# A change to a kernel

A Trainium2 kernel in Tile. Each change is traced through the code before it is run; then its result is given, and at the end why.

## The inputs

From the reference program:

~~~python
D_MODEL = 1024
BATCH = 1
SEQ = 1024
DEPTH = 1
DEC_BATCH = 8
DEC_SEQ = 8
PAST_LEN = 8192
PAGE_SIZE = 128
N_MIXERS = 4
G = D_MODEL // N_MIXERS
N_BLOCKS = 10
D_IN = N_BLOCKS * G
SC_WIDTH = 3
POOL_WINDOWS = (2, 4, 8, 16)
N_POOL = len(POOL_WINDOWS)
POOL_CH = G // N_POOL
POOL_BUF = max(POOL_WINDOWS) - 1
HGRN_HEADS = 4
HGRN_DK = G // HGRN_HEADS
HGRN_DV = G // HGRN_HEADS
HGRN_CHUNK = 64
CONF_WIDTH = 31
D_FF = -(-8 * D_MODEL // (3 * 256)) * 256
EPS = 1e-6
F_MIN = 1e-20
kernel_name = 'hybrid_shortconv_pool_hgrn2_conformer_step'
_drawn_inputs = setup_inputs
def setup_inputs(seed: int = 0) -> dict:
    key = jax.random.key(seed)
    ks = jax.random.split(key, 32)
    def nrm(k, shape, s):
        return jax.random.normal(k, shape, jnp.float32) * s
    def gain(k, shape):
        return 1.0 + 0.05 * jax.random.normal(k, shape, jnp.float32)
    return {
        'x_prompt': nrm(ks[0], (BATCH, SEQ, D_MODEL), 1.0),
        'x_sample': nrm(ks[1], (DEC_BATCH, DEC_SEQ, D_MODEL), 1.0),
        'state_conv': nrm(ks[2], (DEC_BATCH, DEPTH, SC_WIDTH - 1, G), 1.0),
        'state_pool': nrm(ks[3], (DEC_BATCH, DEPTH, POOL_BUF, G), 1.0),
        'state_hgrn': nrm(ks[4], (DEC_BATCH, DEPTH, HGRN_HEADS, HGRN_DK, HGRN_DV), 0.5),
        'state_conf': nrm(ks[5], (DEC_BATCH, DEPTH, CONF_WIDTH - 1, G), 0.5),
        'norm_mix_pre': gain(ks[6], (DEPTH, D_MODEL)),
        'norm_mix_post': gain(ks[7], (DEPTH, D_MODEL)),
        'w_in': nrm(ks[8], (DEPTH, D_MODEL, D_IN), D_MODEL ** -0.5),
        'conv_w': nrm(ks[9], (DEPTH, SC_WIDTH, G), SC_WIDTH ** -0.5),
        'pool_w': nrm(ks[10], (DEPTH, N_POOL, POOL_CH, POOL_CH), POOL_CH ** -0.5),
        'pool_scale': gain(ks[11], (DEPTH, G)),
        'hgrn_lb': nrm(ks[12], (DEPTH, G), 0.5),
        'hgrn_norm': gain(ks[13], (DEPTH, G)),
        'conf_dw': nrm(ks[14], (DEPTH, CONF_WIDTH, G), CONF_WIDTH ** -0.5),
        'conf_b': nrm(ks[15], (DEPTH, G), 0.02),
        'conf_ln_g': gain(ks[16], (DEPTH, G)),
        'conf_ln_b': nrm(ks[17], (DEPTH, G), 0.02),
        'w_out': nrm(ks[18], (DEPTH, N_MIXERS * G, D_MODEL), (N_MIXERS * G) ** -0.5),
        'norm_ffn_pre': gain(ks[19], (DEPTH, D_MODEL)),
        'norm_ffn_post': gain(ks[20], (DEPTH, D_MODEL)),
        'w_gate': nrm(ks[21], (DEPTH, D_MODEL, D_FF), D_MODEL ** -0.5),
        'w_up': nrm(ks[22], (DEPTH, D_MODEL, D_FF), D_MODEL ** -0.5),
        'w_down': nrm(ks[23], (DEPTH, D_FF, D_MODEL), D_FF ** -0.5),
    }
def setup_inputs(seed=0):
    import zlib
    import numpy as np
    out = dict(_drawn_inputs(seed))
    spreads = {}
    factors = {'hgrn_norm': 3.449, 'conf_b': 4.77, 'conf_ln_g': 2.777, 'conf_ln_b': 8.0}
    for name, (base, spread) in spreads.items():
        noise = np.random.default_rng([zlib.crc32(name.encode()), seed]).standard_normal(out[name].shape)
        drawn = base * np.exp(spread * noise) if base else spread * noise
        out[name] = __import__('jax').numpy.asarray(drawn.astype(out[name].dtype))
    for name, factor in factors.items():
        out[name] = (out[name] * factor).astype(out[name].dtype)
    return out
~~~

## The kernel

This version passes the check below. Parts that the changes do not touch are left out, as marked.

~~~python
from contextlib import ExitStack
from itertools import islice
import numpy as np
import concourse.bass as bass
import concourse.tile as tile
from concourse import mybir
F32 = mybir.dt.float32
F32R = mybir.dt.float32r
I32 = mybir.dt.int32
U32 = mybir.dt.uint32
AF = mybir.ActivationFunctionType
ALU = mybir.AluOpType
AX = mybir.AxisListType
PSUM = bass.MemoryType.PSUM
P = 128
SEQ = 1024
NB, TB = 8, 8
NT = SEQ + NB * TB
D = 1024
KT = D // P
G = 256
NF = 22
EPS = 1e-6
F_MIN = 1e-20
CH = [(0, 256), (256, 384), (640, 448)]
NG = SEQ // P
GRP = [(i * P, P) for i in range(NG)] + [(SEQ, NB * TB)]
GO = [i * P for i in range(NG)] + [NT - P]
PW = 272
NPAIR = 8
HG = [range(16, 19), range(19, 22)]
DC = [(0, 448), (448, 384), (832, 256)]
PIECES = (0, 544, 272, 816)
BIG = float(2.0 ** 33)
MAGIC = 0x5F3759DF
_PAR = [("g_mix", 8), ("g_mixpost", 8), ("g_ffn", 8), ("g_ffnpost", 8), ("conv_w", 6), ("pool_scale", 2),
# ... lines 37 to 41 left out
NPAR = _o
C_ID, C_HO, C_INV, C_SEL, C_IC, C_BM = 0, 128, 130, 132, 134, 166
NCON = 174
def body(ctx, tc, xT, win, wout, wgu, wdn, par, con, msk, poolw, s_conv, s_pool, s_hgrn, s_conf,
         yT, o_conv_p, o_pool_p, o_hgrn_p, o_conf_p, o_conv_s, o_pool_s, o_hgrn_s, o_conf_s, hd, hx):
    nc = tc.nc
    V, S, PE, GP, SY = nc.vector, nc.scalar, nc.tensor, nc.gpsimd, nc.sync
    cnt = [0]
    def T(pool, shape, tag, dt=F32, bufs=None):
        cnt[0] += 1
        kw = {} if bufs is None else {"bufs": bufs}
        return pool.tile(shape, dt, tag=tag, name=f"{tag}_{cnt[0]}", **kw)
    def TT(out, a, b, op=ALU.mult, eng=None):
        (eng or V).tensor_tensor(out, a, b, op)
    def TS(out, a, s1, s2, op0=ALU.mult, op1=ALU.add, eng=None):
        (eng or V).tensor_scalar(out=out, in0=a, scalar1=s1, scalar2=s2, op0=op0, op1=op1)
    def STT(out, a, s, b, op0=ALU.mult, op1=ALU.add, eng=None):
        (eng or V).scalar_tensor_tensor(out=out, in0=a, scalar=s, in1=b, op0=op0, op1=op1)
    def f32(ap):
        return ap.bitcast(F32)
    ph1, ph12 = ExitStack(), ExitStack()
    const = ctx.enter_context(tc.tile_pool(name="const", bufs=1, side="right"))
    xp = ctx.enter_context(tc.tile_pool(name="xp", bufs=1, side="right"))
    wp = ctx.enter_context(tc.tile_pool(name="wp", bufs=4, reuse_waits="tile"))
    mp = ph1.enter_context(tc.tile_pool(name="mp", bufs=1))
    yp = ph1.enter_context(tc.tile_pool(name="yp", bufs=1))
# ... lines 68 to 73 left out
    def pc(name, i):
        return prm[:, PCOL[name] + i:PCOL[name] + i + 1]
# ... lines 76 to 79 left out
    XH = [T(xp, [P, NT], f"xh{k}", F32R) for k in range(KT)]
    XL = [T(xp, [P, NT], f"xl{k}", F32R) for k in range(KT)]
    def rsqrt_steps(src, shape, scale, tag):
        def t(i, dt=F32):
            return T(const, shape, f"rs_{tag}{i}", dt)
# ... lines 85 to 97 left out
    def rsqrt(*args):
        for y in rsqrt_steps(*args):
            pass
        return y
    def rsqrt_pow(src, shape, scale, tag):
        m, y = T(const, shape, f"rs_{tag}m"), T(const, shape, f"rs_{tag}y")
        TS(m, src, scale, EPS)
        GP.tensor_tensor(y, m, mhalf[:, :1].to_broadcast(shape), ALU.pow)
        return y
    def load_w(src, kt=4):
        raw = T(wp, [P, 4 * P], "raw").rearrange("p (k c) -> p k c", c=P)
        SY.dma_start(raw, src)
        return raw
    def split_w(raw, hl):
        S.copy(hl[:, 0], raw)
        TT(hl[:, 1], raw, f32(hl[:, 0]), ALU.subtract)
    def mm_part(ps, hls, k, c):
        hl, kk, (o, n) = hls[k // 4], k % 4, CH[c]
        for wi, X in ((0, XH), (0, XL), (1, XH)):
            PE.matmul(ps[c][:, :n], hl[:, wi, kk], X[k][:, o:o + n], start=k == 0 and wi == 0 and X is XH,
                      stop=k == KT - 1 and wi == 1)
    mmp = ph12.enter_context(tc.tile_pool(name="mm", bufs=6, space=PSUM))
    smp = ph12.enter_context(tc.tile_pool(name="sm", bufs=2, space=PSUM))
    def sm():
        return T(smp, [P, 512], "sm")
    def mm3():
        return [T(mmp, [P, 512], "mm") for _ in CH]
    def ht(n=NT):
        return T(mp, [P, 16 + SEQ + NB * 24], "h", bufs=6)[:, :n]
    def zt(shape=None):
        return T(mp, shape or [P, NT], "z", bufs=2)
    def ut(n):
        return T(mp, [P, n], "u", bufs=2)
    ys = [T(yp, [P, NT], f"y{k}") for k in range(KT)]
    e = T(const, [P, 2], "lbe")
    mx = T(const, [P, 2], "lbm")
    V.tensor_copy(mx, prm[:, PCOL["lb"]:PCOL["lb"] + 2])
    TT(e, prm[:, PCOL["lb"]:PCOL["lb"] + 2], mx, ALU.subtract)
    S.activation(e, e, AF.Exp)
    V.reciprocal(mx, e)
    TT(e, e, mx)
    low = T(const, [P, 2], "low")
    oml = T(const, [P, 2], "oml")
    TT(low, e, e, ALU.subtract)
    TS(oml, low, -1.0, 1.0)
    def bcast(ps, col, n, off=0):
        PE.transpose(ps[:, off:off + n], col[:n].to_broadcast([n, P]), ident[:n, :n])
    wraw, wq = {}, {}
    def load_unit(n):
        wraw[n] = [load_w(win[n][:, h * 4:h * 4 + 4]) for h in range(2)]
    def prep_unit(n):
        if n not in wraw:
            load_unit(n)
        wq[n] = []
        for raw in wraw.pop(n):
            hl = T(wp, [P, 2, 4 * P], "wop", F32R).rearrange("p w (k c) -> p w k c", c=P)
            split_w(raw, hl)
            wq[n].append(hl)
    UNITS = (12, 10, 8, 18, 16, 13, 19, 11, 9, 17, 4, 2, 6, 0, 5, 3, 7, 1, 14, 15)
    U0, U1, U2, U3 = UNITS[:4]
    def load_half(n, h):
        wraw.setdefault(n, []).append(load_w(win[n][:, h * 4:h * 4 + 4]))
    def load_x(k, *cols):
        for o, n in cols or [(0, NT)]:
            SY.dma_start(ys[k][:, o:o + n], xT[k * P:(k + 1) * P, o:o + n])
    load_half(U0, 0)
    load_x(0, CH[0], (CH[1][0], NT - CH[1][0]))
    load_x(1)
    load_half(U0, 1)
    load_x(2)
    load_half(U1, 0)
    load_x(3)
    SY.dma_start(cst, con)
    load_x(4)
    load_half(U1, 1)
    for k in range(5, KT):
        load_x(k)
    load_unit(U2)
    SY.dma_start(taps, par[:, NPAR:])
    def split_x(k, scale, parts):
        for o, n in parts:
            if scale is None:
                S.copy(XH[k][:, o:o + n], ys[k][:, o:o + n])
                TT(XL[k][:, o:o + n], ys[k][:, o:o + n], f32(XH[k][:, o:o + n]), ALU.subtract)
            else:
                S.activation(XH[k][:, o:o + n], ys[k][:, o:o + n], AF.Copy, scale=scale)
                STT(XL[k][:, o:o + n], ys[k][:, o:o + n], scale, f32(XH[k][:, o:o + n]), ALU.mult, ALU.subtract)
    def mm_unit(n, *ks):
        for k in ks:
            for c in range(len(CH)):
                mm_part(pu[n], wq[n], k, c)
    def banks():
        return [T(mmp, [P, 512], "mm") for _ in CH]
    def prep_half(n, h):
        hl = T(wp, [P, 2, 4 * P], "wop", F32R).rearrange("p w (k c) -> p w k c", c=P)
        split_w(wraw[n][h], hl)
        wq.setdefault(n, []).append(hl)
    pu = {}
    HF, HQ, zv = {}, {}, []
    with tc.manual_schedule(engines={mybir.EngineType.Activation, mybir.EngineType.DVE, mybir.EngineType.PE}):
        sq = {}
        pu[U0], pu[U1] = banks(), banks()
        def square(k):
            sq[k] = ht(NT)
            S.activation(sq[k], ys[k], AF.Square)
            if k:
                TT(sq[0], sq[0], sq[k], ALU.add)
        prep_half(U0, 0)
        for k in range(KT):
            split_x(k, pc("g_mix", k), CH if k == 0 else [(0, NT)])
            if k == 1:
                prep_half(U0, 1)
            if k in (2, 5):
                prep_half(U1, k // 5)
            if k >= 1:
                square(k - 1)
            mm_unit(U0, k)
            if k >= 3:
                mm_unit(U1, k - 3)
        square(KT - 1)
        zv.append(zt())
        for c, (o, n) in enumerate(CH):
            S.copy(zv[0][:, o:o + n], pu[U0][c][:, :n])
        st = sm()
        V.memset(st[64:, 8:9], 1.0)
        for i, (go, gn) in enumerate(GRP):
            PE.matmul(st[:gn, i:i + 1], sq[0][:, go:go + gn], ones[:, :1], start=True, stop=True, skip_group_check=True)
        mm_unit(U1, 5)
        for r0 in rsqrt_steps(st[:, :9], [P, 9], 1.0 / D, "x"):
            pass
        prep_half(U2, 0)
        prep_half(U2, 1)
        load_unit(U3)
        mm_unit(U1, 6)
        pu[U2] = banks()
        rb0 = ht(NT)
        for c, (o, n) in enumerate(CH):
            ps = sm()
            for i, (go, gn) in enumerate(GRP):
                if o <= go < o + n:
                    bcast(ps, r0[:, i:i + 1], gn, go - o)
            S.copy(rb0[:, o:o + n], ps[:, :n])
            if c == 1:
                mm_unit(U1, 7)
        mm_unit(U2, *range(KT))
        def scale_x(k):
            if k >= 6:
                S.activation(XH[k], ys[k], AF.Copy, scale=pc("g_mix", k))
            else:
                STT(ys[k], ys[k], pc("g_mix", k), rb0, ALU.mult, ALU.mult)
                S.copy(XH[k], ys[k])
        def low_x(k):
            if k >= 6:
                STT(XL[k], ys[k], pc("g_mix", k), f32(XH[k]), ALU.mult, ALU.subtract)
            else:
                TT(XL[k], ys[k], f32(XH[k]), ALU.subtract)
        def evac_r(n):
            t = ht()
            for c, (o, w) in enumerate(CH):
                TT(t[:, o:o + w], pu[n][c][:, :w], rb0[:, o:o + w])
            return t
        for k in (6, 7):
            TT(ys[k], ys[k], rb0, eng=GP)
        for k in range(KT):
            scale_x(k)
            if k >= 1:
                low_x(k - 1)
            if k in (1, 2):
                prep_half(U3, k - 1)
            if k == 3:
                HF[0] = evac_r(U1)
            if k == 6:
                HQ[0] = evac_r(U2)
        low_x(KT - 1)
        S.activation(HF[0], HF[0], AF.Sigmoid)
        S.activation(HQ[0], HQ[0], AF.Silu)
    MM = 0.1135
    first, crit, bulk, due = [], [], [], []
    state = {"budget": 0.0, "tiny": 0}
    def fill(work, blocked):
        for g in list(work):
            if g not in blocked:
                try:
                    cost = next(g)
                except StopIteration:
                    next(w for w in (first, crit, bulk) if g in w).remove(g)
                    continue
                if cost is not None:
                    return cost
                blocked.append(g)
        return None
    def hook(budget):
        state["budget"] += budget
        for cost, fn in due:
            fn()
            state["budget"] -= cost
        due.clear()
        blocked = []
        while state["budget"] > 0:
            cost = fill(first + crit, blocked)
            if cost is None:
                cost = fill(bulk, blocked)
                if cost is None:
                    break
            elif cost < 0:
                state["tiny"] += 1
                if state["tiny"] % 3 == 0:
                    cost -= fill(bulk, blocked) or 0.0
            state["budget"] -= abs(cost)
        state["budget"] = min(state["budget"], 0.0)
    def drive(products):
        for n in products:
            hook(n * MM)
    def until(ready):
        for _ in range(10000):
            if ready():
                return
            hook(1.0)
        raise RuntimeError("no progress")
    free = {"h": 4, "z": 1, "u": 2, "sm": 2, "mm": 6, "v": 1, "attn": 1}
    def take(**want):
        while any(free[r] < n for r, n in want.items()):
            yield None
        give(**{r: -n for r, n in want.items()})
    def give(**got):
        for r, n in got.items():
            free[r] += n
    def pe(cost):
        state["budget"] += cost
    def chain(*gens):
        for g in gens:
            yield from g
    def run(gen):
        for _ in gen:
            pass
    done = set()
    def after(name):
        while name not in done:
            yield None
    def wait(n=1):
        for _ in range(n):
            yield None
    SP = 3
    def stats_rstd(sq, scale, tag, rhs=None, w=1):
        yield from take(sm=1)
        st = sm()
        for i, go in enumerate(GO):
            PE.matmul(st[:, i * w:(i + 1) * w], sq[:, go:go + P], ones[:, :1] if rhs is None else rhs,
                      start=True, stop=True, skip_group_check=True)
            pe(0.22)
            if i % SP == SP - 1:
                yield None
        yield from wait(1)
        held = True
        for r in rsqrt_steps(st[:, :9 * w], [P, 9 * w], scale, tag):
            if held:
                give(sm=1)
                held = False
            yield -0.2
        yield from wait(1)
        return r
    mk = T(mp, [P, P + 3 * 64], "mk", U32)
    SY.dma_start(mk, msk)
    MSK = {1: mk[:, 0:P], 4: mk[:, P:P + 64], 8: mk[:, P + 64:P + 128], 16: mk[:, P + 128:P + 192]}
    pw = T(mp, [P, 2, P], "pw")
    SY.dma_start(pw, poolw)
    attn = T(mp, [P, NG + 1, 2, P], "attn")
    GP.memset(attn, 0.0)
    qz = [T(mp, [P, 2, 256], f"qz{i}") for i in range(2)]
    for t in qz:
        GP.memset(t, 0.0)
    sbd = [T(mp, [P, P], f"sbd{i}") for i in range(3)]
    for t in sbd:
        GP.memset(t, 0.0)
    def pchunks(ps):
        return [((o, min(n, SEQ - o)), ps[c][:, :min(n, SEQ - o)]) for c, (o, n) in enumerate(CH)]
    def sample(ps):
        o, n = CH[-1]
        return ps[-1][:, SEQ - o:n].rearrange("p (b t) -> p b t", t=8)
    def evac(ps, out, func=AF.Copy):
        for c, (o, n) in enumerate(CH):
            S.activation(out[:, o:o + n], ps[c][:, :n], func)
    LW = 1
    sg, uu = {}, {}
    US = 30 + SEQ
    OFF = 10
    def d_gate(j, ps):
        yield from take(z=1)
        sg[j] = zt()
        evac(ps, sg[j], AF.Sigmoid)
        give(mm=3)
    def d_val(j, ps):
        yield from take(u=1)
# ... lines 391 to 402 left out
        TT(us[:, :, 30:38], sample(ps), g[:, SEQ:].rearrange("p (b t) -> p b t", t=8))
        give(mm=3, z=1)
        SY.dma_start(o_conf_p[j], u[:, SEQ:US])
        SY.dma_start(o_conf_s[j], us[:, :, 8:38])
# ... lines 407 to 449 left out
        give(u=1)
# ... lines 451 to 454 left out
        yield from take(h=2)
# ... lines 456 to 473 left out
        give(h=2)
# ... lines 475 to 490 left out
    def a_u(j, ps):
        yield from take(z=1)
        zu[j] = zt()
        evac(ps, zu[j])
        give(mm=3)
    def a_c(j, ps):
        yield from after(("acc", 0))
        while j not in zu:
            yield from wait(LW)
        yield from take(u=1)
# ... lines 501 to 509 left out
        TT(cs[:, :, 2:10], sample(ps), z[:, SEQ:].rearrange("p (b t) -> p b t", t=8))
        give(mm=3, z=1)
        SY.dma_start(o_conv_p[j], cu[:, SEQ:SEQ + 2])
        SY.dma_start(o_conv_s[j], cs[:, :, 8:10])
# ... lines 514 to 525 left out
        give(u=1)
        done.add(("conv a", j))
    def a_b(j, ps):
        yield from after(("conv a", j))
        for c, (o, n) in enumerate(CH):
            TT(ys[j][:, o:o + n], ps[c][:, :n], ys[j][:, o:o + n])
            yield 0.5
        give(mm=3)
        done.add(("y", j))
    BW = 16 + SEQ + NB * 24
    def b_p(j, ps):
        yield from take(u=1)
# ... lines 538 to 544 left out
        S.copy(s[:, :, 16:24], sample(ps))
        give(mm=3)
        SY.dma_start(o_pool_p[j], p[:, SEQ + 1:SEQ + 16])
        SY.dma_start(o_pool_s[j], s[:, :, 9:24])
        bulk.insert(0, b_pool(j, p, s))
    def b_pool(j, p, s):
        yield from after(("acc", j))
        yield from wait(2 * LW)
        yield from take(h=2)
# ... lines 554 to 557 left out
        tiles = [ht(BW) for _ in range(2)]
        for i in range(steps):
            nxt = tiles[i % 2]
            lo = 2 * sh - 1
            if i < steps - 1:
                TT(nxt[:, lo:], cur[:, lo:], cur[:, lo - sh:BW - sh], ALU.add)
            else:
                STT(nxt[:, lo:], cur[:, lo - sh:BW - sh], sel, cur[:, lo:])
            cur, sh = nxt, 2 * sh
            yield 1.4
        pool = tiles[steps % 2][:, :NT]
# ... lines 569 to 575 left out
        give(u=1, h=1)
# ... lines 577 to 586 left out
        give(h=1)
        done.add(("y", 2 + j))
    HV = {}
    def c_f(j, ps):
        yield from take(h=1)
        f = ht()
        evac(ps, f, AF.Sigmoid)
        give(mm=3)
        HF[j] = f
    def c_q(j, ps):
        yield from take(h=1)
        q = ht()
        evac(ps, q, AF.Silu)
        give(mm=3)
        HQ[j] = q
        crit.append(hgrn(j))
    def c_v(j, ps):
        if ps is None:
            z = zv[0]
        else:
            yield from take(z=1)
            z = zt()
            evac(ps, z)
            give(mm=3)
        yield from wait(2 * LW)
        yield from take(v=1)
# ... lines 613 to 629 left out
        give(z=1)
        HV[j] = v
        done.add(("v", j))
    HEADS = (slice(0, 64), slice(64, 128))
    def hgrn(j):
# ... lines 635 to 637 left out
        yield from take(h=1)
# ... lines 639 to 646 left out
        for hf, (o, n) in enumerate(((0, 512), (512, NT - 512))):
# ... lines 648 to 660 left out
            yield 1.1
            STT(bv[:, :, 0], kh[:, :, 0], 1.0 / BIG, fh[:, :, 1], ALU.mult, ALU.mult)
            TS(bv[:, :, 1], kh[:, :, 1], 1.0 / BIG, 0.0)
            STT(bv[:, :, 3], bv[:, :, 3], 1.0 / BIG, bv[:, :, 2], ALU.mult, ALU.mult)
            TT(bv[:, :, 3], bv[:, :, 3], kh[:, :, 3])
            STT(bv[:, :, 2], bv[:, :, 2], 1.0 / BIG, kh[:, :, 2], ALU.mult, ALU.mult)
            yield 1.2
            yield from wait(LW)
            if not hf:
                yield from take(attn=1)
            yield from take(sm=2)
            pss = [sm(), sm()]
            for g in range(4):
                for h, hs in enumerate(HEADS):
                    PE.matmul(pss[h][:, g * P:(g + 1) * P], kb[hs, g * P:(g + 1) * P], qa[hs, g * P:(g + 1) * P],
                              start=True, stop=True, skip_group_check=True)
                    pe(0.3)
            yield from wait(LW)
            for h in range(2):
                V.copy_predicated(attn[:, hf * 4:hf * 4 + 4, h], MSK[1].unsqueeze(1).to_broadcast([P, 4, P]),
                                  pss[h].rearrange("p (g t) -> p g t", t=P))
                yield 0.7
            give(sm=2)
            if hf:
                yield from take(sm=2)
                pss = [sm(), sm()]
                for h, hs in enumerate(HEADS):
                    PE.matmul(pss[h][:64, :64], kb[hs, 512:], qa[hs, 512:], start=True, stop=True)
                yield from wait(LW)
                for h in range(2):
                    V.copy_predicated(attn[:64, NG, h, :64], MSK[1][:64, :64], pss[h][:64, :64])
                give(sm=2)
                yield 0.3
            give(h=1)
        yield from take(h=1)
        t2 = ht(NT // 2).rearrange("p (b r) -> p b r", r=2)
        f2, q2, k2 = (t.rearrange("p (b r) -> p b r", r=2) for t in (f, q, kk))
        TT(t2, f2[:, :, 0].rearrange("p (b r) -> p b r", r=2), f2[:, :, 1].rearrange("p (b r) -> p b r", r=2))
        yield 0.6
        TT(q, q, f)
        yield 1.2
        TT(q2[:, :, 1], q2[:, :, 1], f2[:, :, 0])
        yield 0.6
        TT(qv[:, :, 2:4], qv[:, :, 2:4], t2[:, :, 0:1].to_broadcast([P, NT // 4, 2]))
        qb, kb_ = ({b: t[:, :NT if b == 4 else SEQ].rearrange("p (m two r) -> p m two r", two=2, r=b)
                    for b in (4, 8, 16, 32, 64)} for t in (q, kk))
        def spread_q(b):
            per = P // (2 * b)
            for hf in range(2):
                for h, hs in enumerate(HEADS):
                    S.copy(qz[hf][hs, h].rearrange("p (m r) -> p m r", r=b),
                           qb[b][hs, hf * 4 * per:(hf + 1) * 4 * per, 1, :])
        spread_q(4)
        yield 0.6
        TT(k2[:, :, 0], k2[:, :, 0], f2[:, :, 1])
        yield 0.6
        TT(kv[:, :, 0:2], kv[:, :, 0:2], t2[:, :, 1:2].to_broadcast([P, NT // 4, 2]))
        yield 0.6
        tots = {4: T(mp, [P, NT // 4], "tot4")}
        TT(tots[4], t2[:, :, 0], t2[:, :, 1])
        give(h=2)
        yield 0.4
        yield from wait(LW)
        for b in (4, 8, 16, 32, 64):
            n = NT if b == 4 else SEQ
            nblk = n // (2 * b)
            per = P // (2 * b)
            rows = P - b if b >= 16 else P
            pss = []
            for hf in range(2):
                yield from take(sm=1)
                ps = sm()
                pss.append(ps)
                for g in range(4):
                    o = (hf * 4 + g) * P
                    PE.matmul(ps[:rows, g * P:(g + 1) * P], kk[:, o:o + rows], qz[hf][:, :, g * 64:(g + 1) * 64],
                              start=True, stop=True, skip_group_check=True)
                    pe(0.22)
            yield from wait(LW)
            for hf, ps in enumerate(pss):
                ab = attn[:, hf * 4:hf * 4 + 4].rearrange("p g h (i two r) -> p (g h) i two r", i=per, two=2, r=b)
                pb = ps.rearrange("p (g i r) -> p g i r", i=per, r=b)
                if b < 16:
                    V.copy_predicated(
                        ab[:, :, :, 1, :],
                        MSK[b].rearrange("p (i r) -> p i r", r=b).unsqueeze(1).to_broadcast([P, NG, per, b]), pb)
                    yield 0.6
                else:
                    for i in range(per):
                        S.copy(ab[i * 2 * b:i * 2 * b + b, :, i, 1, :], pb[i * 2 * b:i * 2 * b + b, :, i, :])
            give(sm=2)
            if b == 4:
                yield from take(sm=2)
                pss = [sm(), sm()]
                for h, hs in enumerate(HEADS):
                    PE.matmul(pss[h][:64, :32], kk[hs, SEQ:], qb[4][hs, SEQ // 8:, 1, :], start=True, stop=True)
                yield from wait(LW)
                for h in range(2):
                    V.copy_predicated(
                        attn[:64, NG, h, :64].rearrange("p (i two r) -> p i two r", two=2, r=4)[:, :, 1, :],
                        MSK[4][:64, :32].rearrange("p (i r) -> p i r", r=4),
                        pss[h][:64, :32].rearrange("p (i r) -> p i r", r=4))
                give(sm=2)
                yield 0.2
            tv = tots[b][:, :2 * nblk].rearrange("p (m two) -> p m two", two=2)
            qr, kl = qb[b][:, :, 1, :], kb_[b][:, :, 0, :]
            TT(qr, qr, tv[:, :, 0:1].to_broadcast([P, nblk, b]))
            if b < 64:
                spread_q(2 * b)
            yield 0.6
            TT(kl, kl, tv[:, :, 1:2].to_broadcast([P, nblk, b]))
            yield 0.6
            tots[2 * b] = T(mp, [P, nblk], f"tot{2 * b}")
            TT(tots[2 * b], tv[:, :, 0], tv[:, :, 1])
            yield 0.2
            yield from wait(LW)
        yield from after(("v", j))
        v = HV[j]
        o_sb, sqo = q, kk
        s0 = T(mp, [P, 8, P], "s0")
        SY.dma_start(s0, s_hgrn[j])
        def k_token(g, tp):
            go, gn = GRP[g]
            PE.transpose(tp[:gn], kk[:, go:go + gn], ident)
            pe(0.11)
        def k_evac(g, tp):
            gn = GRP[g][1]
            kt = T(mp, [P, P], "khat", bufs=2)
            S.copy(kt[:gn], tp[:gn])
            return kt
        yield from take(sm=1)
# ... lines 792 to 794 left out
        give(sm=1)
        yield from wait(LW)
        for g in range(9):
# ... lines 798 to 800 left out
            op, up, tp = (ps[:, i * P:(i + 1) * P] for i in range(3))
            if g < 8:
                PE.matmul(up, kt[:gn], v[:gn, g], start=True, stop=True, skip_group_check=True)
                k_token(g + 1, tp)
                pe(0.22)
            for h, hs in enumerate(HEADS):
                PE.matmul(op[hs, :gn], v[:gn, g, hs], attn[:gn, g, h, :gn], start=True, stop=g == 0,
                          skip_group_check=True)
                pe(0.22)
            if g == 8:
                for b in range(NB):
                    PE.matmul(op[:, b * 8:(b + 1) * 8], s0[:, b], q[:, SEQ + b * 8:SEQ + (b + 1) * 8],
                              start=False, stop=True, skip_group_check=True)
                    pe(0.2)
                    if b % SP == SP - 1:
                        yield None
                give(attn=1)
            elif g > 0:
                PE.matmul(op[:, :gn], sbd[g % 3], q[:, go:go + gn], start=False, stop=True, skip_group_check=True)
                pe(0.22)
            yield from wait(LW)
            S.copy(o_sb[:, go:go + gn], op[:, :gn])
            S.activation(sqo[:, go:go + gn], op[:, :gn], AF.Square)
            if g < 8:
                nkt = k_evac(g + 1, tp)
                nx = sbd[(g + 1) % 3]
                for h, hs in enumerate(HEADS):
                    if g == 0:
                        V.tensor_copy(nx[hs, hs], up[hs, hs])
                    else:
                        STT(nx[hs, hs], sbd[g % 3][hs, hs], tots[128][hs, g:g + 1], up[hs, hs])
                give(sm=1)
                kt = nkt
                if g == 7:
                    for hs in HEADS:
                        SY.dma_start(o_hgrn_p[j][hs], nx[hs, hs])
                yield 0.4
            else:
                give(sm=1)
                yield from take(z=1)
                vx = zt([64, 2, 8, 64])
                for h, hs in enumerate(HEADS):
                    TT(vx[:, h], v[:64, 8, hs].unsqueeze(1).to_broadcast([64, 8, 64]),
                       cst[:64, C_BM:C_BM + 8].unsqueeze(2).to_broadcast([64, 8, 64]))
                    yield 0.6
                yield from wait(LW)
                yield from take(sm=1)
                up = sm()
                for h, hs in enumerate(HEADS):
                    PE.matmul(up[hs, :], kt[:64, hs], vx[:, h].rearrange("p b d -> p (b d)"), start=True, stop=True,
                              skip_group_check=True)
                    pe(0.9)
                give(v=1)
                for hs in HEADS:
                    TT(s0[hs, :, hs], s0[hs, :, hs], tots[8][hs, SEQ // 8:].unsqueeze(2).to_broadcast([64, 8, 64]))
                yield 1.2
                for hs in HEADS:
                    TT(s0[hs, :, hs], s0[hs, :, hs], up[hs].rearrange("p (b d) -> p b d", d=64), ALU.add)
                give(sm=1, z=1)
                for hs in HEADS:
                    SY.dma_start(o_hgrn_s[j][hs], s0[hs, :, hs])
                yield 0.6
        r = yield from stats_rstd(sqo, 1.0 / 64, "hd", rhs=headones, w=2)
        give(h=1)
        yield from take(z=1)
        rx = zt([P, 18, 64])
        S.copy(rx, r.unsqueeze(2).to_broadcast([P, 18, 64]))
        rx = rx.rearrange("p (g h) d -> p g (h d)", h=2)
        yield from wait(2 * LW)
        for c, (o, n) in enumerate(CH):
            yield from take(sm=1)
            ps = sm()
            for i, go in enumerate(GO):
                if o <= go < o + n:
                    PE.transpose(ps[:, go - o:go - o + P], rx[:, i], ident)
                    pe(0.11)
            yield from wait(LW)
            STT(ys[4 + j][:, o:o + n], o_sb[:, o:o + n], pc("hnorm", j), ps[:, :n], ALU.mult, ALU.mult)
            give(sm=1)
            yield 0.5
        give(z=1, h=1)
        done.add(("hgrn", j))
    def c_g(j, ps):
        yield from take(z=1)
        z = zt()
        evac(ps, z, AF.Silu)
        give(mm=3)
        yield from after(("hgrn", j))
        yield from wait(LW)
        for c, (o, n) in enumerate(CH):
            TT(ys[4 + j][:, o:o + n], ys[4 + j][:, o:o + n], z[:, o:o + n])
            yield 0.5
        give(z=1)
        done.add(("y", 4 + j))
    HANDLERS = {18: (d_gate, 0), 19: (d_gate, 1), 16: (d_val, 0), 17: (d_val, 1), 10: (c_f, 0), 11: (c_f, 1),
                12: (c_v, 0), 13: (c_v, 1), 8: (c_q, 0), 9: (c_q, 1), 14: (c_g, 0), 15: (c_g, 1),
                4: (a_u, 0), 5: (a_u, 1), 2: (a_c, 0), 3: (a_c, 1), 0: (a_b, 0), 1: (a_b, 1), 6: (b_p, 0), 7: (b_p, 1)}
    korder = (6, 7, 2, 3, 0, 1, 4, 5)
    reached = [0]
    def prep_steps(n):
        for raw in wraw.pop(n):
            hl = T(wp, [P, 2, 4 * P], "wop", F32R).rearrange("p w (k c) -> p w k c", c=P)
            split_w(raw, hl)
            wq.setdefault(n, []).append(hl)
            yield 0.6
    def unit(n, ps):
        order = korder if n == UNITS[-1] else range(KT)
        for k in order:
            hl, kk = wq[n][k // 4], k % 4
            for wi, X in ((0, XH), (0, XL), (1, XH)):
                for c, (o, w) in enumerate(CH):
                    PE.matmul(ps[c][:, :w], hl[:, wi, kk], X[k][:, o:o + w], start=k == order[0] and wi == 0 and X is XH,
                              stop=k == order[-1] and wi == 1)
                if wi == 1:
                    reached[0] += n == UNITS[-1]
                if wi == 1 or X is XH:
                    yield 8 if wi else 4
    turns = {"wop": 0, "raw": 0}
    WO = []
    rawp = [(wp, 4)]
    def wop(pools):
        pool, bufs = pools[turns["wop"] % len(pools)]
        turns["wop"] += len(pools) > 1
        return T(pool, [P, 2, 4 * P], "wop", F32R, bufs=bufs)
    def raw2k():
        pool, bufs = rawp[turns["raw"] % len(rawp)]
        turns["raw"] += 1
        return T(pool, [P, 2 * PW if bufs == 3 else 4 * P], "raw", bufs=bufs)[:, :4 * P]
    def split2k(raw, hl):
        S.copy(hl[:, 0], raw)
        TT(hl[:, 1], raw, f32(hl[:, 0]), ALU.subtract)
    def out_steps(pools):
        n = len(WO)
        WO.append([wop(pools) for h in range(2)])
        raws = [raw2k() for h in range(2)]
        for h in range(2):
            SY.dma_start(raws[h].rearrange("p (k c) -> p k c", c=P), wout[n][:, h * 4:h * 4 + 4])
        for h in (1, 0):
            yield 0.6
            split2k(raws[h], WO[n][h])
    def prep_out(pools):
        for _ in out_steps(pools):
            pass
    def put_y():
        for i, k in enumerate(korder):
            while reached[0] <= i:
                yield None
            yield from after(("y", k))
            for o, n in ([(0, NT)] if k != korder[-1] else [(o, PW) for o in PIECES]):
                S.copy(XH[k][:, o:o + n], ys[k][:, o:o + n])
                if n == NT:
                    yield None
                TT(XL[k][:, o:o + n], ys[k][:, o:o + n], f32(XH[k][:, o:o + n]), ALU.subtract)
                yield n * 0.0011
    with tc.manual_schedule(engines={mybir.EngineType.PE, mybir.EngineType.DVE}):
        for i, n in enumerate(UNITS):
            handler, j = HANDLERS[n]
            nxt = UNITS[i + 1] if i + 1 < len(UNITS) else None
            if n in pu:
                if n == U2:
                    first.append(c_v(0, None))
                    crit.append(hgrn(0))
                continue
            until(lambda: n in wq and len(wq[n]) == 2 and free["mm"] >= 3)
            give(mm=-3)
            ps = mm3()
            if nxt is not None:
                load_unit(nxt)
                first.append(chain(wait(3), prep_steps(nxt)))
            else:
                bulk.insert(0, chain(out_steps([(wp, 4)]), put_y()))
            if n == U3:
                state["budget"] = -12.0
            drive(unit(n, ps))
            del wq[n]
            first.append(handler(j, ps))
        bulk.insert(0, out_steps([(wp, 4)]))
        until(lambda: not first and not crit and not bulk)
    ph1.close()
    ph12.close()
    psp = ctx.enter_context(tc.tile_pool(name="psp", bufs=8, space=PSUM, reuse_waits="tile"))
    def bank():
        return T(psp, [P, 512], "p")
    phm, phw, ph3a = (ExitStack() for _ in range(3))
    px = ctx.enter_context(tc.tile_pool(name="px", bufs=9, side="right", reuse_waits="tile"))
    pm = phm.enter_context(tc.tile_pool(name="pm", bufs=1, side="right", reuse_waits="tile"))
    wqa = ctx.enter_context(tc.tile_pool(name="wqa", bufs=1, reuse_waits="tile"))
    wqb = phw.enter_context(tc.tile_pool(name="wqb", bufs=1, reuse_waits="tile"))
    WOPS = [(wqa, 6)] * 2 + [(wp, 4)] * 4 + [(wqa, 6)] * 4
    LAG = 2
    def stats(sq, n, st=None, last=True):
        gr = [min(a, n - P) for a in range(0, n, P)]
        first = st is None
        if first:
            st = bank()
        for i, a in enumerate(gr):
            PE.matmul(st[:, i:i + 1], sq[:, a:a + P], ones[:, :1], start=first and i == 0, stop=last, skip_group_check=True)
        return st, gr
    def spread(r, gr):
        ps = bank()
        for i, a in enumerate(gr):
            bcast(ps, r[:, i:i + 1], P, a)
        return ps
    def wide(ap):
        return ap.unsqueeze(1).to_broadcast([P, 4, PW])
    X2 = {}
    xTk = xT.rearrange("(k p) t -> p k t", p=P)
    x1k = yT.rearrange("(k p) t -> p k t", p=P)
    HALF = (slice(0, 4), slice(4, 8))
    def project(q):
        o = PIECES[q]
        m, acc = M[q], A[q]
        group = 3 if q == 0 else 1
        order = (5, 6, 7, 0, 1, 2, 3, 4) if q == 3 else range(KT)
        for n0 in range(0, KT, group):
            nts = [order[i] for i in range(n0, min(n0 + group, KT))]
            ps = {nt: bank() for nt in nts}
            for part in ((korder[:-1], korder[-1:]) if group > 1 else (korder[:4], korder[4:])):
                for nt in nts:
                    while len(WO) < min(nt + 3, KT):
                        prep_out([(wqa if len(WO) < 5 else wqb, 6)])
                    for k in part:
                        for wi, X in ((0, XH), (0, XL), (1, XH)):
                            kk = (k % 4) * P
                            PE.matmul(ps[nt][:, :PW], WO[nt][k // 4][:, wi, kk:kk + P], X[k][:, o:o + PW],
                                      start=k == korder[0] and wi == 0 and X is XH, stop=k == korder[-1] and wi == 1)
                    if part[-1] == korder[-1]:
# ... lines 1028 to 1037 left out
    def norm(sq, n, tag):
        st, gr = stats(sq, n)
        yield None
        for r in rsqrt_steps(st[:, :len(gr)], [P, len(gr)], 1.0 / D, tag):
            yield -0.2
        for _ in range(LAG):
            yield None
        rb = spread(r, gr)
        yield None
        return rb
# ... lines 1048 to 1094 left out
    TOP = {}
# ... lines 1096 to 1099 left out
        tiles = X2.pop(2 * pr) + X2.pop(2 * pr + 1)
# ... lines 1101 to 1111 left out
    TT_ = {}
    def split_t(pr):
        tiles = TT_[pr]
        for name, t in (("t2", tiles[3]), ("t3", tiles[2]), ("t4", tiles[1])):
            hi = T(tpp, [P, 4, PW], f"{name}_{pr}", F32R)
            S.copy(hi, t)
            lo = T(px, [P, 4, PW], "x", F32R)
            TT(lo, t, f32(hi), ALU.subtract)
            TOP[name, pr] = hi, lo
            yield 1.2
    def put_t1(pr):
        o = PIECES[2 * pr + 1]
        for k in range(4):
            S.copy(XH[k][:, o:o + PW], T1[pr][:, k])
            TT(XL[k][:, o:o + PW], T1[pr][:, k], f32(XH[k][:, o:o + PW]), ALU.subtract)
            yield 0.36
    def load_hidden(i):
        blk = [raw2k() for _ in range(4)]
        for b in range(4):
            SY.dma_start(blk[b], wgu[i][:, b])
        return blk
    def prep_plain(i, pool, raws=None):
        if raws is None:
            raws = load_hidden(i)
            for _ in range(4):
                yield None
        hid[i] = [wop([pool]) for _ in range(4)]
        for raw, hl in zip(raws, hid[i]):
            split2k(raw, hl)
            yield 0.6
# ... lines 1142 to 1176 left out
    PL = (16, 17, 18)
    NPL = len(PL)
    M, A = [{} for _ in range(4)], [[] for _ in range(4)]
# ... lines 1180 to 1195 left out
                    def post(ps=ps[1], g0=g0, o=o):
                        hst = T(pm, [P, PW], "sqa", bufs=2)
                        TT(hst, ps[:, :PW], g0)
                        SY.dma_start(hd[i][:, o:o + PW], hst)
# ... lines 1200 to 1212 left out
    for _ in range(6):
        next(prep[0], None)
        state["budget"] -= 0.6
        drive(islice(pj, 1))
    crit[:] = [chain(*prep), res[0], res[1], res[3], res[2]]
    for i in range(NPL):
        run(prep[i])
# ... lines 1220 to 1224 left out
    run(res[2])
    drive(chain(plain(PL[0], 2), plain(PL[1], 2)))
    run(chain(*crit))
    del crit[:]
    bulk.append(combos(1))
    drive(plain(PL[0], 3))
    run(chain(*bulk))
    del bulk[:]
    phw.close()
    tpp = ctx.enter_context(tc.tile_pool(name="tpp", bufs=1, reuse_waits="tile"))
    gate = [True]
    bulk += [split_t(0), put_t1(0), split_t(1)]
    drive(chain(plain(PL[2], 2), plain(PL[1], 3)))
    bulk.insert(1, prep_hidden(0, gate))
    drive(plain(PL[2], 3))
    gate[0] = False
    bulk.append(put_t1(1))
    run(chain(*bulk))
    for cost, fn in due:
        fn()
# ... lines 1245 to 1247 left out
    w4 = ctx.enter_context(tc.tile_pool(name="w4", bufs=1, reuse_waits="tile"))
    w3 = ph3a.enter_context(tc.tile_pool(name="w3", bufs=1, reuse_waits="tile"))
    def xop(name, pr):
        if name in ("t2", "t3", "t4"):
            return lambda kk, w: TOP[name, pr][w][:, kk]
        off, half = {"b11": (0, 0), "b21": (4, 0), "b22": (4, 1), "t1": (0, 1)}[name]
        o = PIECES[2 * pr + half]
        return lambda kk, w: (XH, XL)[w][off + kk][:, o:o + PW]
    OPS = ("b11", "t2", "t1", "b21", "t3", "b22", "t4")
    quads = {}
    def strassen(i, pr):
# ... lines 1259 to 1261 left out
        else:
            if i % 2 == 0:
                quads[pr] = T(px, [P, 4, PW], "x")
            hst = quads[pr][:, 2 * (i % 2):2 * (i % 2) + 2]
        def prod(ps, wop, name, first):
            x = xop(name, pr)
            for kk in range(4):
                for wi, xi in ((0, 0), (0, 1), (1, 0)):
                    PE.matmul(ps[:, :PW], wop[:, wi, kk * P:(kk + 1) * P], x(kk, xi),
                              start=first and kk == 0 and wi == 0 and xi == 0, stop=kk == 3 and wi == 1,
                              skip_group_check=True)
        def buf(tag):
            return T(w3, [P, PW], tag, bufs=2)
# ... lines 1275 to 1324 left out
    def put_split(t, to):
        hi = T(w3, [P, PW], "hi", F32R, bufs=3)
        S.copy(hi, t)
        TT(t.bitcast(F32R), t, f32(hi), ALU.subtract)
        for dst, src in zip(to, (f32(hi), t)):
            SY.dma_start(dst, src)
    def together(*gens):
        for _ in zip(*gens):
            for _ in range(2):
                if later:
                    later.pop(0)()
# ... lines 1336 to 1338 left out
    XS = [f"x{'hl'[i % 2]}{i // 2}" for i in range(2 * KT)]
    room = [None] * 4 + list(range(8)) + [None] * 3 + list(range(8, 16))
    def take():
        i = room.pop(0)
        t = T(px, [P, 4, PW], "x", F32R).rearrange("p a b -> p (a b)") if i is None else T(xp, [P, NT], XS[i], F32R)
        return i, t
    def start_wd(g, j):
        ks = HG[g]
        raw = raw2k()[:, :len(ks) * P]
        SY.dma_start(raw.rearrange("p (k c) -> p k c", c=P), wdn[j][:, ks[0]:ks[-1] + 1])
        return raw
    def split_wd(g, raw, pool=None):
        hl = wop([pool] if pool else WOPS)[:, :, :len(HG[g]) * P]
        split2k(raw, hl)
        return hl
    def load_wd(g, j, pool=None):
        return split_wd(g, start_wd(g, j), pool)
    def down(ps, g, wd, c, more=False, first=True):
        o, n = DC[c]
        for kk, k in enumerate(HG[g]):
            for wi, xi in ((0, 0), (0, 1), (1, 0)):
                PE.matmul(ps[:, :n], wd[:, wi, kk * P:(kk + 1) * P], hops[k][xi][:, o:o + n],
                          start=first and kk == 0 and wi == 0 and xi == 0,
                          stop=not more and k == HG[g][-1] and wi == 1)
    NL = 0
    NQ = KT // 2
    NGP = NPAIR // 2
    xop2 = {}
    class Stream:
        def __init__(self, items, ahead):
            self.items, self.raws, self.ahead = list(items), [], ahead
        def start(self):
            while self.items and len(self.raws) < self.ahead:
                begin, work = self.items.pop(0)
                self.raws.append((begin(), work))
        def step(self, n=1):
            for _ in range(n):
                self.start()
                if self.raws:
                    raw, work = self.raws.pop(0)
                    work(raw)
                    self.start()
# ... lines 1381 to 1383 left out
        def begin():
            if g:
                return None
            raw = T(w4, [P, 2 * PW], "raw", bufs=3).rearrange("p (q c) -> p q c", c=PW)
            SY.dma_start(raw, src[:, :2 * PW].rearrange("p (q c) -> p q c", c=PW))
            return raw
        def work(raw):
            i, t = take()
            if g:
                if mark:
                    TT(gate1, mark[0], mark[0], ALU.add, eng=GP)
                GP.dma_start(t, src.bitcast(F32R))
            t = t.rearrange("p (w q c) -> p w q c", w=2, q=2)
            if not g:
                S.copy(t[:, 0], raw)
                TT(t[:, 1], raw, f32(t[:, 0]), ALU.subtract, eng=V if e % 2 else GP)
            xop2[p, name] = t, i
# ... lines 1401 to 1404 left out
            def begin():
                raw = T(w4, [P, 2 * PW], "raw", bufs=3)[:, :n]
                SY.dma_start(raw, hd[k][:, o:o + n])
                return raw
            def work(raw):
                if c == 0:
                    hops[k] = [take()[1] for _ in range(2)]
                hi, lo = (h[:, o:o + n] for h in hops[k])
                S.copy(hi, raw)
                TT(lo, raw, f32(hi), ALU.subtract, eng=GP)
# ... lines 1415 to 1418 left out
    def load_ws(g, j):
        raws = [raw2k() for _ in range(2)]
        for raw, jj in zip(raws, (j, j + NQ)):
            SY.dma_start(raw.rearrange("p (k c) -> p k c", c=P), wdn[jj][:, 4 * g:4 * g + 4])
        return raws
# ... lines 1424 to 1447 left out
        at = {"b11": (ha, 0, 2), "b21": (ha, 1, 2), "t1": (h1, 0, 1), "t2": (h1, 2, 1), "t4": (hc, 0, 1), "t3": (h2, 0, 2),
              "b22": (h2, 1, 2)}
        out.update({n: [[h[:, w, (b + q * d) * P:(b + q * d + 1) * P] for q in range(2)] for w in range(2)]
                    for n, (h, b, d) in at.items()})
    def down2(g, j, pr, ws, accp):
        a, b, c = bank(), bank(), bank()
        oa, ob = PIECES[2 * pr], PIECES[2 * pr + 1]
        def prod(ps, name, first):
            for q in range(2):
                x = xop2[2 * g + q, name][0]
                for wi, xi in ((0, 0), (0, 1), (1, 0)):
                    PE.matmul(ps[:, :PW], ws[name][wi][q], x[:, xi, pr], start=first and q == 0 and wi == 0 and xi == 0,
                              stop=q == 1 and wi == 1, skip_group_check=True)
        def add(jj, o, ps):
            y = acc[jj][:, o:o + PW]
            TT(y, ps[:, :PW], y, ALU.add)
# ... lines 1464 to 1468 left out
        else:
            TT(y, a[:, :PW], y, ALU.add)
        for ps, name, first, jj, o in ((b, "t2", True, j, ob), (c, "t1", True, j + NQ, ob), (a, "b21", False, j, oa),
                                       (b, "t3", False, j + NQ, ob), (c, "b22", False, j, ob), (b, "t4", False, j + NQ, oa)):
            prod(ps, name, first)
            yield
            y = acc[jj][:, o:o + PW]
# ... lines 1476 to 1480 left out
    def add_p1(jj, q, eng=None):
        for pr in range(2):
            y = acc[jj][:, PIECES[2 * pr + q]:PIECES[2 * pr + q] + PW]
            TT(y, accp[pr][:, jj % NQ], y, ALU.add, eng=eng)
# ... lines 1485 to 1511 left out
    hp = ctx.enter_context(tc.tile_pool(name="hp", bufs=1, reuse_waits="tile"))
# ... lines 1513 to 1516 left out
    rawp.append((hq.enter_context(tc.tile_pool(name="hq", bufs=1, reuse_waits="tile")), 3))
# ... lines 1518 to 1549 left out
    hf = ctx.enter_context(tc.tile_pool(name="hf", bufs=1, reuse_waits="tile"))
# ... lines 1551 to 1574 left out
    with tc.manual_schedule(engines={mybir.EngineType.Activation, mybir.EngineType.DVE, mybir.EngineType.PE, mybir.EngineType.Pool}):
# ... lines 1576 to 1579 left out
        def ahead(i):
            if 0 < i < len(steps):
                c, j = steps[i]
                wds[c, NL, j] = load_wd(NL, j, (hf, 1) if i % 3 == 1 else (wqa, 6))
                if c == 0:
                    wds[NL + 1, j] = load_wd(NL + 1, j, (wp, 4) if j < 4 else (wqa, 6))
# ... lines 1586 to 1588 left out
        for i, (c, j) in enumerate(steps):
# ... lines 1590 to 1601 left out
            down(ps, NL, wds[c, NL, j], c, more=True)
            down(ps, NL + 1, wds[NL + 1, j], c, first=False)
            y = acc[j][:, o:o + n]
            TT(y, ps[:, :n], y, ALU.add)
# ... lines 1606 to 1643 left out
_OUTS = [("yT", (D, NT)), ("conv_p", (2, P, 2)), ("pool_p", (2, P, 15)), ("hgrn_p", (2, P, 64)),
         ("conf_p", (2, P, 30)), ("conv_s", (2, P, 8, 2)), ("pool_s", (2, P, 8, 15)), ("hgrn_s", (2, P, 8, 64)),
         ("conf_s", (2, P, 8, 30)), ("hd", (NF, P, NT)), ("hx", (NPAIR, 7, P, 4 * PW))]
def kernel(**inputs):
# ... lines 1648 to 1651 left out
    def units(w):
        return c(w.reshape(KT, P, -1, P).transpose(2, 1, 0, 3))
    def cols(v):
        return v.reshape(-1, P).T
    def state(s):
        return c(s[:, 0].transpose(2, 0, 1).reshape(2, P, NB, -1))
# ... lines 1658 to 1677 left out
    args = [nc.dram_tensor(k, v.shape, mybir.dt.from_np(v.dtype), kind="ExternalInput").ap() for k, v in ins.items()]
    args += [nc.dram_tensor(k, s, F32, kind="ExternalOutput").ap() for k, s in _OUTS]
# ... lines 1680 to 1683 left out
    def back(s, n):
        return c(s.reshape(G, n, -1).transpose(1, 2, 0)[:, None])
    def heads(s):
        return c(s.reshape(4, 64, -1, 64).transpose(2, 0, 1, 3)[:, None])
# ... lines 1688 to 1691 left out
~~~

## The check

Each version is built for the chip and then run in the instruction-level simulator with its race detector on. The run must end, and the outputs must be finite and agree with the reference within bounds. A version can fail by a data race, a semaphore race, a deadlock, NaN or inf, wrong values, a read of memory that it has not written, or a refusal by the build. The simulator fills memory that was never written with NaN and refuses most reads of bytes that still belong to an earlier tile. Tile gives a tile its slot at its first write; tiles of one tag take their slots in the order in which the code first writes them, while other ready work may be reordered; a deadlock over slots is found when the kernel is built.

## Change 1, to the kernel above

~~~diff
--- before.py
+++ after.py
@@ -154,7 +154,7 @@
             split_w(raw, hl)
             wq[n].append(hl)
     UNITS = (12, 10, 8, 18, 16, 13, 19, 11, 9, 17, 4, 2, 6, 0, 5, 3, 7, 1, 14, 15)
-    U0, U1, U2, U3 = UNITS[:4]
+    U0, U1, U2, U3, U4 = UNITS[:5]
     def load_half(n, h):
         wraw.setdefault(n, []).append(load_w(win[n][:, h * 4:h * 4 + 4]))
     def load_x(k, *cols):
@@ -266,9 +266,13 @@
                 prep_half(U3, k - 1)
             if k == 3:
                 HF[0] = evac_r(U1)
+            if k == 4:
+                load_unit(U4)
             if k == 6:
                 HQ[0] = evac_r(U2)
         low_x(KT - 1)
+        prep_half(U4, 0)
+        prep_half(U4, 1)
         S.activation(HF[0], HF[0], AF.Sigmoid)
         S.activation(HQ[0], HQ[0], AF.Silu)
     MM = 0.1135
@@ -965,8 +969,9 @@
             give(mm=-3)
             ps = mm3()
             if nxt is not None:
-                load_unit(nxt)
-                first.append(chain(wait(3), prep_steps(nxt)))
+                if n != U3:
+                    load_unit(nxt)
+                    first.append(chain(wait(3), prep_steps(nxt)))
             else:
                 bulk.insert(0, chain(out_steps([(wp, 4)]), put_y()))
             if n == U3:
~~~

### Trace

1. The hunks, in order.
- Hunk 1: adds the name `U4 = UNITS[4]` = 16; U0..U3 stay 12, 10, 8, 18.
- Hunk 2: at `k == 4` of the `scale_x` loop, `load_unit(U4)`: two "raw" tiles of pool `wp` (`bufs=4`, `reuse_waits="tile"`), two SY DMAs from `win[16]`. After `low_x(KT - 1)`, `prep_half(U4, 0/1)`: two "wop" tiles of `wp`, each written by an `S.copy` and a V subtract, inside the manual schedule of ACT, DVE and PE.
- Hunk 3: for `n == U3` the main loop skips `load_unit(nxt)` and `prep_steps(nxt)`; `nxt` = 16.

2. Raw slots. Write order: r0 U0h0, r1 U0h1, r2 U1h0, r3 U1h1, r4/r5 U2, r6/r7 U3, new r8/r9 U4. With four slots r8, r9 need the release of r4, r5, whose readers are `prep_half(U2, 0/1)`, written well before the loop. r6, r7 are live until `prep_half(U3, k - 1)` at k = 1, 2. At k = 4 both needed slots are freeable. Source `win[n][:, h * 4:h * 4 + 4]` has the usual shape.

3. Wop slots. Write order: w0, w1 (U0), w2, w3 (U1), w4, w5 (U2), w6, w7 (U3), new w8, w9 (U4). At w8's first write, w6 and w7 are live, since U3's matmuls come in the main loop. w8 and w9 therefore need w4 and w5 released. Their readers are `mm_unit(U2, *range(KT))`, placed before the `scale_x` loop. Two free plus two live makes four: the count fits exactly.

4. Can that slot wait close a cycle? The ACT instruction `S.copy(hl[:, 0], raw)` for w8 waits on U2's matmuls. Those need w4/w5 (slots from U0's release), XH/XL from `split_x`, and `pu[U2] = banks()`, taking U0's banks after `S.copy(zv[0][:, o:o + n], pu[U0][c][:, :n])`. All of these precede the new copy in ACT and DVE program order. The `scale_x` writes to `XH[k]` already wait on the same matmuls, so the new wait is met when reached. Nothing U2 needs sits behind it.

5. Neighbours on each engine. ACT: the two copies come after `scale_x(7)` and before `S.activation(HF[0], HF[0], AF.Sigmoid)`; Sigmoid and Silu are merely delayed. DVE: the two subtracts follow `low_x(7)`, each waiting on its ACT copy and raw DMA. U3's matmuls need XH/XL and w6/w7, all earlier. Operands are SBUF only, F32R output, by `split_w`. The read of `raw` follows its DMA, a dependency Tile tracks on the tile.

6. Python state, main loop by hand.
- i = 0, 1, 2: `n in pu`, continue; at U2 `c_v(0, None)` and `hgrn(0)` are queued.
- i = 3, n = 18: `len(wq[18]) == 2`, `free["mm"]` 6 to 3; no load; budget −12; `del wq[18]`.
- i = 4, n = 16: `wq[16]` holds exactly two tiles from `setdefault(...).append`; `free["mm"]` = 3, so `until` returns at once. `load_unit(13)` takes r10, r11 (r6, r7 released), `prep_steps(13)` writes w10, w11 into the slots of w6, w7, whose readers are U3's matmuls, already issued.
- i = 19, n = 15: `out_steps` branch, untouched.
`16 in pu` is false, so unit 16 is multiplied after the rescale, on the normalised XH/XL. `wraw[16]` is never popped; nothing reads it again. Halves are appended h = 0 then 1, matching `wq[n][k // 4]`.

7. What goes with the removed block? One generator in `first` with `wait(3)` and two yields of 0.6. It took no `take`/`give` tokens. Its removal leaves 1.2 more budget during U3, so `c_v(0)` and `hgrn(0)` steps are emitted earlier. U3's hooks add 8 × (4 + 8) × 0.1135 = 10.9 against −12, so the budget would not turn positive in U3 at all: each `hook` ends with `min(budget, 0)` and no `fill` runs. In the old code `until` at i = 4 then spun `hook(1.0)` until `wq[16]` filled, advancing `c_v`, `d_gate(0)` and `hgrn(0)`. Correcting the sentence above: the new code emits unit 16's first matmuls before these steps, so they shift later relative to PE.

8. Does that shift break a handoff? At i = 4 `give(mm=-3)` brings mm to 0; U4's banks are the other three of six, freed by `evac_r(U2)` or `evac_r(U1)`. The budget is about −1.1 and turns positive by the second or third hook, so `d_gate(0)` takes z (1 to 0), writes `sg[0]` and gives mm = 3 long before `d_val(0)` is appended after `drive`. `c_v(0, None)` takes no z and later gives one. The middle lines of d_val, c_v, hgrn and d_conv are left out; their visible tokens `take(u=1)`, `take(v=1)`, `take(h=1)` guard the slot counts under any interleave.

9. Weighing. No step reached a fault. Values are unaffected: same weights, same operands, same accumulation flags. The riskiest new access is the write of w8/w9 into U2's wop slots under the manual schedule; it is closed by `mm_unit(U2, *range(KT))` standing earlier in program order. The residual risk is a slot deadlock from the altered interleave. The forecast is a pass.

Verdict before the run: it passes the check (chance of passing: 88 in 100).

### Result

The version deadlocked.

~~~text
DeadlockException: Deadlock detected!
Tile s0_287_2297 (needed by I-2298, InstDMACopy from kernel.py::785) is waiting for a slot of tag 's0' of pool 'mp' (bufs=1); all of that tag's slots are held by s0_170_1269.
Tile u_259_2041 (needed by I-2042, InstMemset from kernel.py::544) is waiting for a slot of tag 'u' of pool 'mp' (bufs=2); all of that tag's slots are held by u_205_1562, u_239_1869.
Tile raw_279_2202 (needed by I-2203, InstDMACopy from kernel.py::109) is waiting for a slot of tag 'raw' of pool 'wp' (bufs=4); all of that tag's slots are held by raw_243_1889, raw_244_1891, raw_257_2034, raw_258_2036.
Tile wop_266_2099 (needed by I-2100, InstTensorCopy from kernel.py::112) is waiting for a slot of tag 'wop' of pool 'wp' (bufs=4); all of that tag's slots are held by wop_219_1724, wop_220_1727, wop_247_1955, wop_248_1958.
Tile z_238_1865 (needed by I-1866, InstActivation from kernel.py::383) is waiting for a slot of tag 'z' of pool 'mp' (bufs=2); all of that tag's slots are held by z_130_912, z_228_1808.
Tile tot8_231_1827 (needed by I-1828, InstTensorTensor from kernel.py::55) is waiting for a slot of tag 'tot8' of pool 'mp' (bufs=1); all of that tag's slots are held by tot8_139_1016.
If the tiles on a line above must be live at the same time, raise bufs= for their tag or give some of them another tag.
  line 1685, in kernel: with tile.TileContext(nc) as tc, ExitStack() as ctx:
~~~

## Trying a fix

Tag `tot8` of pool `mp` has one slot: tot8_231, first written by I-1828, waits for tot8_139. By the numbering these likely belong to `hgrn(1)` and `hgrn(0)`. `hgrn(0)` reads `tots[8]` last in its g == 8 `TT(s0...)`, yet its `give(attn=1)` comes earlier, before `take(z=1)`, `wait(LW)` and `take(sm=1)`. While it pauses there, `hgrn(1)` can take attn and emit its own `tots[8]`. DVE keeps program order, so I-1828 waits for a later DVE read. Hunk 3 set this off: skipping unit 16's load and `prep_steps` removes the spin in `until` and shifts the interleave; step 8's token argument misses `tot8`, which has no token. The other lines likely queue behind DVE. A repair can hold `hgrn(1)` until that read is emitted; waiting at the allocation holds no sm and leaves the prefetch whole.

~~~diff
--- before.py
+++ after.py
@@ -775,4 +775,6 @@
             TT(kl, kl, tv[:, :, 1:2].to_broadcast([P, nblk, b]))
             yield 0.6
+            if b == 4 and j:
+                yield from after(("tot8", j - 1))
             tots[2 * b] = T(mp, [P, nblk], f"tot{2 * b}")
             TT(tots[2 * b], tv[:, :, 0], tv[:, :, 1])
@@ -858,4 +860,5 @@
                 for hs in HEADS:
                     TT(s0[hs, :, hs], s0[hs, :, hs], tots[8][hs, SEQ // 8:].unsqueeze(2).to_broadcast([64, 8, 64]))
+                done.add(("tot8", j))
                 yield 1.2
                 for hs in HEADS:
~~~

The second `tot8` write now follows the last read of the first in DVE order, so its slot can be released. At the new wait `hgrn(1)` has given back its sm tokens and holds no z, so `hgrn(0)` can reach the mark. No tile or byte is added. The remaining risk is another one-slot handoff among left-out lines, or one hidden by this stop; tot4 and tot16 to tot128 have their last uses before `give(attn=1)`. A pass is expected. Chance of passing: 83 in 100.

The patched version passed the check.

The pass confirms that holding back `hgrn(1)`'s `tot8` write, the second of that tag, removes the deadlock; no build of the patched version alone separates the other waiting lines, and it was not run on a chip. It cures the fault for the check and keeps the whole prefetch. It gives up only the freedom of `hgrn(1)` to run past that allocation early. That the other lines queued behind DVE was marked as likely; no deadlock remained.

## Why change 1 failed

The rule comes from the build: a slot is freed only after the last access to its tile, so on an engine held to program order a write that takes over a slot must not stand before an access to the old tile on that engine, nor before work there that such an access on another engine waits for. `manual_schedule` names DVE, and both the `tot8` write and the read of `tots[8]` run there. Before the change only emission timing kept this order; that it did so because `until` advanced `hgrn(0)` while `wq[16]` filled is inferred, since the order of emission is not printed. The build yields no kernel.

On a chip. The build stops while the instructions are being ordered, so no program exists and nothing reaches a chip.

The trace in hindsight. Step 8 went wrong: "their visible tokens `take(u=1)`, `take(v=1)`, `take(h=1)` guard the slot counts under any interleave." It assumed that every shared tag has a token. The printed `free` dict lists h, z, u, sm, mm, v and attn only, while `hgrn`, which runs for j = 0 and 1, allocates `tot4` to `tot128` and `s0` in `mp` with `bufs=1`.

Comparing last uses with `give(attn=1)` shows that `tots[128]` is finished by g = 7, but `tots[8]` and `s0` are used after the give. For `s0` there is a partial hold: `hgrn(1)` allocates it only after `after(("v", j))`, and `c_v(1)` needs the v token that `hgrn(0)` gives back at g = 8. That give stands before the last uses of `s0`, so it does not order them by itself; but the first write of `s0` is a DMA issued from SY, which `manual_schedule` does not name. The patched version passed without a mark for it. No step compared these lines, all of which are printed.

Step 7 first claimed that `c_v(0)` and `hgrn(0)` steps come earlier, which is false, and corrected itself: the shift is later relative to PE (8 × 12 × 0.1135 = 10.9 against −12). Step 8 followed it only to `d_gate(0)`, `d_val(0)` and the z count of `c_v(0, None)`. Step 9 named a slot deadlock as residual risk without locating it. The raw and wop counts of steps 2 and 3 recount correctly.

To carry over. When a change alters how far interleaved generators advance under a manually ordered engine, list every tag whose slots the generators reuse. Where the write that takes over a slot and the last access to the old tile both run on that engine, or that access waits for later work of it, check that a token, a mark or the order of the code puts the write after the access, and that a token is not given back before the access is emitted.
